# A change to a kernel

A Trainium2 kernel in raw Bass. Each change is traced through the code before it is run; then its result is given, and at the end why.

## The inputs

From the reference program:

~~~python
D_MODEL = 1024
BATCH = 1
SEQ = 1024
DEPTH = 2
DEC_BATCH = 8
DEC_SEQ = 8
PAST_LEN = 512
PAGE_SIZE = 128
N_MIXERS = 2
N_GDN = (DEPTH + 1) // 2
N_NSA = DEPTH // 2
GDN_HEADS = 8
GDN_DK = 128
GDN_DV = 128
GDN_CONV = 4
GDN_CHUNK = 64
GDN_QKV = GDN_HEADS * (2 * GDN_DK + GDN_DV)
GDN_IN = GDN_QKV + GDN_HEADS * GDN_DV + 2 * GDN_HEADS
NSA_HEADS = 16
NSA_KV_GROUPS = 2
NSA_HPG = NSA_HEADS // NSA_KV_GROUPS
NSA_DH = 64
NSA_KV_DIM = NSA_KV_GROUPS * NSA_DH
CMP_LEN = 32
CMP_STRIDE = 16
CMP_HID = 256
SEL_BLOCK = 64
SEL_TOP = 16
WINDOW = 512
Q_BLOCK = 128
NSA_IN = NSA_HEADS * NSA_DH + 6 * NSA_KV_DIM + 3 * NSA_HEADS
D_FF = ((-(-8 * D_MODEL // 3) + 255) // 256) * 256
RMS_EPS = 1e-6
L2_EPS = 1e-6
NEG_BIG = -1e30
kernel_name = 'hybrid_gdn_nsa_decoder_step'
~~~

The reference program's inputs, by name, type and shape:

~~~text
x_prompt: float32 [1, 1024, 1024]
x_sample: float32 [8, 8, 1024]
cache_nsa_kv: float32 [1, 40, 128, 4, 2, 64]
cache_nsa_win: float32 [1, 8, 512, 2, 2, 64]
state_gdn: float32 [1, 8, 8, 128, 128]
state_gdn_conv: float32 [1, 8, 3, 3072]
page_table: int32 [8, 4]
norm1_w: float32 [2, 1024]
norm2_w: float32 [2, 1024]
final_norm_w: float32 [1024]
gdn_w_in: float32 [1, 1024, 4112]
gdn_conv_w: float32 [1, 4, 3072]
gdn_A_log: float32 [1, 8]
gdn_dt_bias: float32 [1, 8]
gdn_norm_w: float32 [1, 128]
gdn_w_out: float32 [1, 1024, 1024]
nsa_w_in: float32 [1, 1024, 1840]
nsa_pe_k: float32 [1, 32, 64]
nsa_pe_v: float32 [1, 32, 64]
nsa_cmp_w1_k: float32 [1, 2048, 256]
nsa_cmp_w2_k: float32 [1, 256, 64]
nsa_cmp_w1_v: float32 [1, 2048, 256]
nsa_cmp_w2_v: float32 [1, 256, 64]
nsa_w_out: float32 [1, 1024, 1024]
ffn_w_in: float32 [2, 1024, 5632]
ffn_w_out: float32 [2, 2816, 1024]
~~~

## The kernel

This version passes the check below. Parts that the changes do not touch are left out, as marked.

~~~python
from contextlib import ExitStack
import numpy as np
import concourse.bass as bass
from concourse import mybir
F32 = mybir.dt.float32
I32 = mybir.dt.int32
ALU = mybir.AluOpType
ACT = mybir.ActivationFunctionType
AX = mybir.AxisListType
ds = bass.ds
P = 128
D = 1024
KD = D // P
TP = 1024
NB, TS = 8, 8
NS = NB * TS
NT = TP + NS
HG = 8
# ... lines 19 to 24 left out
DH = 64
NPG = 4
NPHYS = 40
NCMP = 63
# ... lines 29 to 32 left out
CONST = {}
# ... lines 34 to 39 left out
        CONST[name] = (sum(c.shape[1] for c in cols), a.shape[1])
# ... lines 41 to 76 left out
def open_core(nc, ctx, io):
# ... lines 78 to 82 left out
    def sb(name, cols):
        return ctx.enter_context(nc.sbuf_tensor(name, [P, cols], F32))
    c.ct = sb("consts", NCONST)
# ... lines 86 to 98 left out
    c.ps = ctx.enter_context(nc.psum_tensor("ps", [P, 4096], F32))
# ... lines 100 to 103 left out
def const(c, name):
    o, w = CONST[name]
    return c.ct[:, o:o + w]
def take(c, cols):
    a = c.work[:, c.at:c.at + cols]
    c.at += cols
    assert c.at <= c.W, c.at
    return a
def bank(c, b, n=1):
    return c.ps[:, 512 * b:512 * (b + n)]
# ... lines 114 to 124 left out
def sems(nc, ctx, c, *names):
    c.n += 1
    new = [nc.alloc_semaphore(f"{n}_{c.n}") for n in names]
    c.open_sems += new
    return new
# ... lines 130 to 137 left out
    rows = take(c, 9 * D).rearrange("p (t d) -> p t d", t=9)
# ... lines 139 to 141 left out
        ld, ldc, tr, ev, zero, cpy = sems(nc, ctx, c, "loaded", "consts_loaded", "turned", "evacuated", "zeroed", "zero2")
# ... lines 143 to 242 left out
def out_stage(c, nk, src, rhs, wbuf, wl, issued, p, after=None, back=None):
# ... lines 244 to 247 left out
        mm0, mm1, free0, free1, last, upd, sqd, added, summed, root, inv, done = sems(
            nc, ctx, c, "tile0_done", "tile1_done", "tile0_taken", "tile1_taken", "last_tile_chunk", "last_rows_updated", "rows_squared",
            "squares_added", "squares_summed", "rooted", "inverted", "normed")
# ... lines 251 to 330 left out
HK = KD // 2
HT = NT // 2
SUB = HT // 2
# ... lines 334 to 361 left out
def ffn_stages(c, layer, pre, before, which, after):
# ... lines 363 to 378 left out
    with ExitStack() as ctx:
# ... lines 380 to 383 left out
        mixed, wmix, wstep, mm, av, dv, pv = sems(
            nc, ctx, c, "tokens_mixed", "weights_mixed", "weights_chain", "product_done", "scalar_done", "vector_done", "hidden_multiplied")
        with nc.Block() as block:
# ... lines 387 to 405 left out
            def _(pe):
# ... lines 407 to 410 left out
                def product(a, n, w, t, first):
                    for k in range(HK):
                        ins = pe.matmul(acc(a, n), w[:, k, :], t[:, k, a * SUB:(a + 1) * SUB], start=(first and k == 0), stop=(k == HK - 1),
                                        skip_group_check=True)
# ... lines 415 to 535 left out
def gate_stage(c):
# ... lines 537 to 545 left out
    rows = take(c, 2 * P)
# ... lines 547 to 638 left out
CONV_STEP = 2
# ... lines 640 to 655 left out
E_Q, E_K, E_V = [[(3 * j + m + 1) * UNIT for m in range(3)] for j in range(3)]
# ... lines 657 to 682 left out
        self.X, self.Y, self.Z = [512 * b for b in banks]
def gdn_stage(c):
# ... lines 685 to 708 left out
    A, B, Dp, E0, E1, S = g0.X, g0.Y, g0.Z, g1.X, g1.Y, g1.Z
# ... lines 710 to 717 left out
    def ps(base, g, k, height=None, width=None):
# ... lines 719 to 734 left out
    with ExitStack() as ctx:
        names = ["parked", "states_loaded", "states_stored", "state_out", "rows_loaded"] + [f"w{j}_loaded" for j in range(2)]
        (parked, s0l, sns, sto, gl, *wl) = sems(nc, ctx, c, *names)
        (made, taken, hist, conv, sil, sqd, rooted, nconv, kq, vz, vt) = sems(
            nc, ctx, c, "unit_projected", "unit_taken", "history_set", "conv_done", "activated", "squared",
            "root_ready", "conv_rows_kept", "key_query_ready", "gate_ready", "values_ready")
        (p1, a1, egr, e2d, e2r, ltr, xrd, p2, zfree, scaled) = sems(
            nc, ctx, c, "turned_products", "tail_keys", "decays_from_start", "differences", "decays", "l_ready", "x_begun",
            "query_key", "scores_kept", "keys_scaled")
# ... lines 744 to 751 left out
        (oc, osq, oss, ort, yd, dc, pc, first_step) = sems(
            nc, ctx, c, "o_copied", "o_squared", "o_summed", "o_rooted", "y_done", "vector_chain", "params_copied", "first_conv_chain")
        with nc.Block() as block:
# ... lines 755 to 800 left out
            def _(pe):
# ... lines 802 to 804 left out
                def bank_free(n, u, peeled):
                    if not peeled:
                        pe.wait_ge(taken, n * UNITS_A_HEAD + u - 1)
                    elif u >= 2:
                        pe.wait_ge(taken, u - 1)
# ... lines 810 to 846 left out
                            pe.transpose(ps(g.Z, g, k, width=P), blk(kT, g, k, P), const(c, "ident"))
# ... lines 848 to 850 left out
                            mm = pe.transpose(ps(g.X, g, k, width=P), blk(vT, g, k, P), const(c, "ident"))
# ... lines 852 to 919 left out
                    pe.transpose(ps(gs.Z, gs, 0, width=P), blk(kT, gs, 0, P), const(c, "ident"))
                    pe.transpose(ps(gs.Y, gs, 0, width=P), blk(vT, gs, 0, P), const(c, "ident")).then_inc(s1, 1)
# ... lines 922 to 944 left out
                def recurrence(i, fill):
# ... lines 946 to 948 left out
                    for k in range(NC):
# ... lines 950 to 959 left out
                        pe.matmul(c.ps[:, B:B + P], blk(xt, g, k % 4), tok(bv, g, k % 4), start=True, stop=True,
                                  skip_group_check=True).then_inc(ur, 1)
# ... lines 962 to 964 left out
                        pe.matmul(c.ps[:, Dp:Dp + P], tok(kt, g, k % 4), us, start=True, stop=True,
                                  skip_group_check=True).then_inc(dsr, 1)
# ... lines 967 to 990 left out
            def _(act):
# ... lines 992 to 1030 left out
                def log(n, j, m):
# ... lines 1032 to 1034 left out
                    act.activation(rq[j][:, o:o + cnt], unit_acc(u, m), ACT.Ln, bias=const(c, "eps_dk" if j == 0 else "eps"),
                                   scale=float(P) if j == 0 else 1.0).then_inc(taken, 1)
# ... lines 1037 to 1039 left out
                def head(i, more):
# ... lines 1041 to 1047 left out
                    turn = Turn(events, more)
# ... lines 1049 to 1121 left out
            def _(dve):
# ... lines 1123 to 1127 left out
                def conv_tap(n, j, t, settle, first=False):
# ... lines 1129 to 1141 left out
                    ins = dve.scalar_tensor_tensor(out=ys, in0=sview(of, t, TS), scalar=tap, in1=ys, op0=ALU.mult, op1=ALU.add)
# ... lines 1143 to 1149 left out
                def head(i, more):
                    n_chain = [0]
                    def settle(ins):
                        n_chain[0] += 1
                        ins.then_inc(dc, 1)
                        dve.wait_ge(dc, i * CHAIN + n_chain[0])
                    turn = Turn([(E[2] + CONV_STEP * t, lambda j=j, t=t: conv_tap(i + 1, j, t, settle))
# ... lines 1157 to 1177 left out
                        settle(dve.tensor_tensor(grp(xt, g), mask("ident", g), grp(xt, g), ALU.subtract))
# ... lines 1179 to 1197 left out
                    def scale(g, up):
                        dve.wait_ge(egr, i + 1)
                        dve.tensor_tensor(cols(kT, g, P), cols(kT, g, P), cols(eg, g, P), ALU.mult)
                        dve.tensor_tensor(cols(qT, g, P), cols(qT, g, P), cols(eg, g, P), ALU.mult).then_inc(up, 1)
# ... lines 1202 to 1217 left out
                            settle(dve.tensor_tensor(blk(xt, gs, 0), const(c, "ident")[0:NS, 0:NS], blk(xt, gs, 0), ALU.subtract))
# ... lines 1219 to 1264 left out
                    for b in range(NB):
                        ins = dve.scalar_tensor_tensor(out=sn[:, b * P:(b + 1) * P], in0=s0[:, b * P:(b + 1) * P], scalar=eb[:, b:b + 1],
# ... lines 1267 to 1292 left out
            def _(pool):
# ... lines 1294 to 1310 left out
                def head(i, more):
                    turn = Turn([(E[2], lambda j=j: conv_edges(i + 1, j, False)) for j, E in ((0, E_Q), (1, E_K), (2, E_V))], more)
# ... lines 1313 to 1341 left out
    with ExitStack() as ctx:
        back, tr, ev, st_, ow0, ow1 = sems(nc, ctx, c, "residual_back", "turned", "evacuated", "conv_stored", "out_w0_loaded", "out_w1_loaded")
# ... lines 1344 to 1370 left out
def final_stage(c, before):
    nc, io = c.nc, c.io
    c.at = 0
    rows = take(c, 9 * D).rearrange("p (t d) -> p t d", t=9)
    jobs = [(t, k) for t in range(9) for k in range(KD)]
    with ExitStack() as ctx:
        tr, ev, st_, normed, summed, root, inv = sems(nc, ctx, c, "turned", "evacuated", "rows_stored", "normed", "squares_summed", "rooted",
# ... lines 1378 to 1418 left out
    a.qTf = take(c, HG * NT)
    a.qT = a.qTf.rearrange("p (k t) -> p k t", k=HG)
    a.kvT = take(c, 6 * NT).rearrange("p (k t) -> p k t", k=6)
    a.rows = take(c, 9 * 6 * P).rearrange("p (t f) -> p t f", t=9)
    a.gates = take(c, 9 * 48).rearrange("p (t f) -> p t f", t=9)
    a.kc = take(c, 320)
    a.vcp = take(c, P)
# ... lines 1426 to 1449 left out
def nsa_project(c, a, pre, before):
# ... lines 1451 to 1456 left out
    NQ, NK = HG // 2, 3
    with ExitStack() as ctx:
# ... lines 1459 to 1462 left out
        with nc.Block() as block:
# ... lines 1464 to 1498 left out
            def _(dve):
# ... lines 1500 to 1510 left out
                with dve.Fori(0, NK) as i:
                    for j in range(2):
                        dve.wait_ge(mmd[j], i + (NQ + 1))
                        for o, n, acc in proj_parts(c, 3 * j):
                            dve.tensor_copy(like(kvf[:, ds((i * 2 + j) * NT + o, n)], acc), acc).then_inc(free[j], 1)
    park = nc.dram_tensor("decode_gates", (NS, 48), F32).ap()
    jobs = [(t, k) for t in range(9) for k in range(6)]
    with ExitStack() as ctx:
        gm, gd, tr, ev, gst, vn, st = sems(nc, ctx, c, "gates_multiplied", "gates_done", "turned", "evacuated",
                                               "gates_parked", "new_rows_placed", "rows_stored")
        with nc.Block() as block:
            @block.sync
            def _(sp):
# ... lines 1524 to 1532 left out
                for b in range(NB):
                    for n, k in enumerate((3, 5)):
                        o = (b * 2 + n) * P
                        sp.dma_start(a.vnew[0:TS, o:o + P], a.rows[b * TS:(b + 1) * TS, 8, k * P:(k + 1) * P]).then_inc(vn, 16)
                sp.dma_start(io["out2"][0, 0].rearrange("(t p) k g d -> p t (k g d)", p=P), a.rows[:, 0:8, 0:512]).then_inc(st, 16)
                sp.dma_start(io["out3"][0].rearrange("b t k g d -> (b t) (k g d)"), a.rows[0:NS, 8, 0:512]).then_inc(st, 16)
                sp.dma_start(io["out4"][0, 0].rearrange("(t p) k g d -> p t (k g d)", p=P), a.rows[:, 4:8, 512:768]).then_inc(st, 16)
                for b in range(NB):
                    sp.dma_start(io["out5"][0, b].rearrange("r k g d -> r (k g d)")[PAST - TS:PAST],
                                 a.rows[b * TS:(b + 1) * TS, 8, 512:768]).then_inc(st, 16)
# ... lines 1543 to 1545 left out
            def _(pe):
# ... lines 1547 to 1553 left out
                for n, (t, k) in enumerate(jobs):
# ... lines 1555 to 1557 left out
                    pe.transpose(bank(c, 1 + n % 7)[0:r, 0:P], a.kvT[:, k, t * P:t * P + r], const(c, "ident")).then_inc(tr, 1)
# ... lines 1559 to 1564 left out
            def _(dve):
                for n, (t, k) in enumerate(jobs):
                    dve.wait_ge(tr, n + 1)
                    r = P if t < 8 else NS
                    dve.tensor_copy(a.rows[0:r, t, k * P:(k + 1) * P], bank(c, 1 + n % 7)[0:r, 0:P]).then_inc(ev, 1)
def compress_stage(c, a):
# ... lines 1571 to 1573 left out
    NW = NPAIR // 8
# ... lines 1575 to 1580 left out
    bias = take(c, 4)
    SLOTS = NB * NPG // 2
    ring = c.xnf[:, 0:SLOTS * 256].rearrange("p (s q f) -> p s q f", s=SLOTS, q=2)
# ... lines 1584 to 1588 left out
    with ExitStack() as ctx:
        wl = sems(nc, ctx, c, *[f"w1_piece{q}_loaded" for q in range(PIECES)])
        pgl = sems(nc, ctx, c, *[f"pages{q}_loaded" for q in range(4)])
        pgs = sems(nc, ctx, c, *[f"pool_pages{q}_loaded" for q in range(4)])
        w2l, pel, tr, kept, pm, bc, hd, om, od = sems(
            nc, ctx, c, "w2_loaded", "positions_loaded", "turned", "pairs_kept", "piece_multiplied", "bias_copied",
            "hidden_done", "out_product", "out_copied")
        with nc.Block() as block:
            def fetch_pages(eng, kind, mine, landed):
                for q in range(4):
                    if kind:
                        eng.wait_ge(tr, 5 + 2 * q)
                    for n in mine:
                        hf, slot = n % 2, 4 * q + n // 2
                        page = eng.value_load(c.pages[0:1, q * 8 + n:q * 8 + n + 1], min_val=0, max_val=NPHYS - 1)
                        eng.dma_start(ring[hf * 64:hf * 64 + 64, slot], pool_d[ds(page, 1), kind].rearrange("o t q f -> (o t) q f")).then_inc(
# ... lines 1605 to 1625 left out
            def _(pe):
                def pairs(kind):
                    pe.wait_ge(pel, 32)
                    for n in range(JOBS):
# ... lines 1630 to 1646 left out
                        mm.then_inc(tr, 1)
# ... lines 1648 to 1666 left out
                for g in range(2):
                    for hf in range(2):
                        mm = pe.matmul(bank(c, 4)[g * DH:(g + 1) * DH, 0:NW], w2[:, 0, hf, :], hid[:, g * 2 + hf, :],
# ... lines 1670 to 1673 left out
                pe.wait_ge(od, 1)
                for n in range(9):
                    m, o = (NCMP, 0) if n == 0 else (NCMPS, 64 + 32 * (n - 1))
                    for g in range(2):
                        r = slice(g * DH, g * DH + m) if n == 0 else slice(0, m)
                        for hf in range(2):
                            mm = pe.matmul(bank(c, 4 + n // 4)[r, (n % 4) * P + g * DH:(n % 4) * P + (g + 1) * DH],
# ... lines 1681 to 1683 left out
            def _(dve):
                def phases(g, first, n):
                    return xp[:, g, :, first // NPH:(first + n) // NPH].rearrange("p h m -> p m h")
                def keep_pairs(kind):
                    if kind:
                        dve.wait_ge(pm, PIECES)
                    for n in range(JOBS):
                        dve.wait_ge(tr, kind * JOBS + n + 1)
# ... lines 1692 to 1700 left out
                def keep_bias(kind):
# ... lines 1702 to 1704 left out
                    for n in range(4):
                        ins = dve.tensor_copy(bias[:, n:n + 1], bank(c, n)[:, NW:NW + 1])
                    ins.then_inc(bc, 1)
                dve.memset(a.vcp, 0.0)
                keep_pairs(0)
                keep_bias(0)
                keep_pairs(1)
                dve.wait_ge(om, 1)
                dve.tensor_copy(a.kc, bank(c, 4)[:, 0:NW]).then_inc(od, 1)
                keep_bias(1)
                dve.wait_ge(om, 2)
                for g in range(2):
                    dve.tensor_copy(a.vcp[g * DH:g * DH + NCMP, g * DH:(g + 1) * DH], bank(c, 4)[g * DH:g * DH + NCMP, g * DH:(g + 1) * DH])
                dve.tensor_copy(a.vcs[0:NCMPS, 0:3 * P], bank(c, 4)[0:NCMPS, P:4 * P])
                dve.tensor_copy(a.vcs[0:NCMPS, 3 * P:7 * P], bank(c, 5)[0:NCMPS, :])
                dve.tensor_copy(a.vcs[0:NCMPS, 7 * P:], bank(c, 6)[0:NCMPS, 0:P]).then_inc(od, 1)
            @block.scalar
            def _(act):
                fetch_pages(act, 0, (2, 3, 4), pgl)
                fetch_pages(act, 1, (2, 3, 4), pgl)
                for kind in range(2):
                    act.wait_ge(bc, kind + 1)
                    if kind:
                        act.wait_ge(om, 1)
                    for n in range(4):
                        ins = act.activation(hid[:, n, :], bank(c, n)[:, 0:NW], ACT.Silu, bias=bias[:, n:n + 1])
                    ins.then_inc(hd, 1)
def prompt_attention(c, a):
# ... lines 1733 to 1752 stand in the diff
    def first_block(i):
        return max(0, i - 4)
    def count(k):
        t, kind, i = steps[k]
        return i + 1 if kind == "s" else i + 1 - first_block(i)
    def buf(k, g):
        return probs[steps[k][1]][steps[k][2] % 2][g]
    def slot(k):
        return 2 * (steps[k][2] % 2) + (steps[k][1] == "w")
    def groups(k):
        if steps[k][1] == "c":
# ... lines 1764 to 1813 stand in the diff
                        m = min(512, n * P - o)
# ... lines 1815 to 1876 stand in the diff
                        scores(k)
                    if 3 <= k:
                        products_of(k - 3)
                    if 2 <= k < NK + 2:
                        turns_of(k - 2)
            @block.vector
            def _(dve):
                chain = [0]
                def settle(ins):
                    chain[0] += 1
                    ins.then_inc(cst, 1)
                    dve.wait_ge(cst, chain[0])
                def gates_of(t, i, br):
                    o = t * 3 + i * 48 + br
                    return gates[:, o:o + 25:24]
                def maxima(k):
                    t, kind, i = steps[k]
# ... lines 1894 to 1909 stand in the diff
                    for g in range(2):
                        dve.wait_ge(ex[g], k + 1)
                    if kind == "c":
                        v = pc.rearrange("p i (g n) -> p g i n", g=2)[:, :, :, 0:NCMP]
                        for g in range(2):
                            ins = dve.tensor_reduce(csum[:, g * QT:(g + 1) * QT], v[:, g], AX.X, ALU.add)
                        settle(ins)
                        settle(dve.reciprocal(csum, csum))
                        settle(dve.tensor_tensor(ccoef.rearrange("p (g i) -> p g i", g=2), csum.rearrange("p (g i) -> p g i", g=2),
                                                 a.gates[:, 0:QT, t * 3:t * 3 + 25:24].rearrange("p i g -> p g i"), ALU.mult))
                        dve.tensor_tensor(ccoef[:, 0:QT + 1:QT], ccoef[:, 0:QT + 1:QT], const(c, "row_has_cmp").to_broadcast([P, 2]),
                                          ALU.mult).then_inc(cf, 1)
                    else:
                        settle(dve.reciprocal(rc[slot(k)], rsum[slot(k)]))
# ... lines 1924 to 1942 stand in the diff
                        maxima(k)
                    if 1 <= k <= NK:
                        coefficients(k - 1)
                    if 2 <= k:
                        keep(k - 2)
            @block.scalar
            def _(act):
                def exps(k):
                    t, kind, i = steps[k]
                    for g in range(2):
                        act.wait_ge(mx[g], k + 1)
                        if kind == "c":
                            v = pc[:, :, g * DH:g * DH + NCMP]
# ... lines 1956 to 1983 stand in the diff
                    t, kind, i = steps[k]
                    pool.wait_ge(cf, k + 1)
                    if kind == "c":
                        for g in range(2):
                            v = pc[:, :, g * DH:g * DH + NCMP]
                            ins = pool.tensor_tensor(v, v, ccoef[:, g * QT:(g + 1) * QT].rearrange("p (i o) -> p i o", o=1).to_broadcast([P, QT, NCMP]),
# ... lines 1990 to 1996 stand in the diff
    nc, io = c.nc, c.io
    SK = PAST + TS
    spare = a.rows.rearrange("p t f -> p (t f)")
    ring = [spare[:, n * 1024:(n + 1) * 1024].rearrange("p (n f) -> p n f", n=NPG) for n in range(6)]
    kv, wn = ring[0:3], ring[3:6]
    c.at = a.free
    kT = take(c, 2 * PAST)
    qb, knew, kcb, vcb, vnb = [[take(c, n) for _ in range(2)] for n in (NS, 2 * TS, 32, P, 2 * P)]
    pts = [take(c, 512) for _ in range(3)]
    small = [take(c, 12) for _ in range(2)]
    nmax, rsum, rc, coef = [[t[:, 3 * n:3 * n + 3] for t in small] for n in range(4)]
    ob = [take(c, P) for _ in range(2)]
    dead = a.kvT[:, 0:2, :].rearrange("p k t -> p (k t)")
    NPB = 2 * SK + NCMPS
    pb = [dead[:, n * NPB:(n + 1) * NPB] for n in range(2)]
    pool_d = io["cache_nsa_kv"][0].rearrange("n p k g d -> n p (k g d)")
    win_d = io["cache_nsa_win"][0].rearrange("b (n p) k g d -> b p n (k g d)", p=P)
    BL = [("s", n, 128 * n, P) for n in range(4)] + [("s", 4, PAST, TS)]
    BL += [("w", n, SK + TS + 128 * n, P) for n in range(4)] + [("w", 4, SK, TS)] + [("c", 0, 2 * SK, NCMPS)]
    GR = [BL[0:4], BL[4:8], BL[8:11]]
    S0, WNEW, W0, C0 = 1024, 2048 - TS, 2048, 1536 + 64
    RANGE = [(C0, 2 * SK, NCMPS), (S0, 0, SK), (WNEW, SK, SK)]
    with ExitStack() as ctx:
        kl = sems(nc, ctx, c, *[f"pages{n}_loaded" for n in range(3)])
        wl = sems(nc, ctx, c, *[f"window{n}_loaded" for n in range(3)])
        kt_, ktc, qc, sc, mk, mx, ex, cf, tr, ev, ev2, pv, cb, ot, od, vc = sems(
            nc, ctx, c, "keys_turned", "keys_copied", "inputs_copied", "scores_done", "masked", "maxima_ready", "probs_ready", "coefficients",
            "probs_turned", "turned_kept", "last_turned_kept", "outputs_done", "combined", "out_turned", "out_kept", "combine_chain")
        with nc.Block() as block:
            @block.gpsimd
            def _(pool):
                for b in range(NB):
                    if b >= 3:
                        pool.wait_ge(pv, b - 2)
                    for n in range(NPG):
                        page = pool.value_load(c.pages[0:1, b * NPG + n:b * NPG + n + 1], min_val=0, max_val=NPHYS - 1)
                        pool.dma_start(kv[b % 3][:, n, :], pool_d[ds(page, 1), :, 256:512].rearrange("o p f -> p (o f)")).then_inc(kl[b % 3], 16)
# ... lines 2034 to 2040 left out
            def _(pe):
                def keys(b):
# ... lines 2043 to 2046 left out
                    for n in range(NPG):
                        pe.transpose(bank(c, 0)[:, n * P:(n + 1) * P], kv[b % 3][:, n, 0:P], const(c, "ident"))
                    for n in range(NPG):
                        mm = pe.transpose(bank(c, 1)[:, n * P:(n + 1) * P], wn[b % 3][:, n, 0:P], const(c, "ident"))
                    mm.then_inc(kt_, 1)
                def scores(b):
                    q, kn, kc = qb[b % 2], knew[b % 2], kcb[b % 2]
                    if b:
                        pe.wait_ge(ex, b)
                    pe.wait_ge(ktc, b + 1)
                    pe.wait_ge(qc, b + 1)
                    pe.nop(nofuse=True)
                    for n, o in enumerate((S0, W0)):
                        for g in range(2):
                            r = slice(g * DH, (g + 1) * DH)
                            pe.matmul(c.ps[r, o:o + PAST], q[r, :], kT[r, n * PAST:(n + 1) * PAST], start=True, stop=True)
                    for g in range(2):
                        r = slice(g * DH, (g + 1) * DH)
                        pe.matmul(c.ps[r, S0 + PAST:S0 + SK], q[r, :], kn[r, 0:TS], start=True, stop=True)
                        pe.matmul(c.ps[r, WNEW:WNEW + TS], q[r, :], kn[r, TS:2 * TS], start=True, stop=True)
                        mm = pe.matmul(c.ps[r, C0:C0 + NCMPS], q[r, :], kc[r, 0:NCMPS], start=True, stop=True)
                    mm.then_inc(sc, 1)
                def turn(b, x):
                    for m, (kind, n, col, w) in enumerate(GR[x]):
                        mm = pe.transpose(bank(c, 5 + x % 2)[0:w, m * P:(m + 1) * P], pb[b % 2][:, col:col + w], const(c, "ident"))
                    mm.then_inc(tr, 1)
                def products(b, x):
                    for m, (kind, n, col, w) in enumerate(GR[x]):
                        br = "csw".index(kind)
                        for g in range(2):
                            r = slice(g * DH, (g + 1) * DH)
                            if kind == "c":
                                v = vcb[b % 2][0:NCMPS, r]
                            elif n == 4:
                                o = "sw".index(kind) * P + g * DH
                                v = vnb[b % 2][0:TS, o:o + DH]
                            else:
                                v = (kv if kind == "s" else wn)[b % 3][:, n, P + g * DH:P + (g + 1) * DH]
                            mm = pe.matmul(bank(c, 7)[r, br * DH:(br + 1) * DH], pts[x][0:w, m * P + g * DH:m * P + (g + 1) * DH], v,
                                           start=(n == 0), stop=(n == 4 or kind == "c"), skip_group_check=True)
                    return mm
                def out_turned(b):
                    pe.wait_ge(cb, b + 1)
                    pe.nop(nofuse=True)
                    pe.transpose(bank(c, 6)[:, 0:P], ob[b % 2], const(c, "ident")).then_inc(ot, 1)
                keys(0)
                scores(0)
                for b in range(NB):
                    if b + 1 < NB:
                        keys(b + 1)
                    pe.wait_ge(ex, b + 1)
# ... lines 2098 to 2101 left out
                    if b >= 2:
                        pe.wait_ge(od, b - 1)
# ... lines 2104 to 2116 left out
                    products(b, 2).then_inc(pv, 1)
                    if b:
                        out_turned(b - 1)
                pe.wait_ge(od, NB - 1)
                out_turned(NB - 1)
            @block.vector
            def _(dve):
# ... lines 2124 to 2133 left out
                def maxima(b):
# ... lines 2135 to 2138 left out
                    for br, (o, _, n) in enumerate(RANGE):
                        dve.tensor_reduce(nmax[b % 2][:, br:br + 1], c.ps[:, o:o + n], AX.X, ALU.max, negate=True).then_inc(mx, 1)
                def keep(b, x):
                    dve.wait_ge(tr, 3 * b + x + 1)
                    if b:
                        dve.wait_ge(pv, b)
                    ws = [w for *_, w in GR[x]]
                    lo = 0
                    while lo < len(ws):
                        hi = lo
                        while hi < len(ws) and ws[hi] == ws[lo]:
                            hi += 1
                        ins = dve.tensor_copy(pts[x][0:ws[lo], lo * P:hi * P], bank(c, 5 + x % 2)[0:ws[lo], lo * P:hi * P])
                        lo = hi
                    ins.then_inc(ev, 1)
                def coefficients(b):
                    n = b % 2
                    dve.wait_ge(ex, b + 1)
                    dve.reciprocal(rc[n], rsum[n]).then_inc(cf, 1)
                    dve.wait_ge(cf, 2 * b + 1)
                    dve.tensor_tensor(coef[n], rc[n], a.sgates[:, b * 3:b * 3 + 3], ALU.mult).then_inc(cf, 1)
                def combine(b):
# ... lines 2161 to 2163 left out
                    dve.wait_ge(cf, 2 * b + 2)
# ... lines 2165 to 2167 left out
                    dve.tensor_scalar(o[:, 0:DH], acc[:, 0:DH], coef[n][:, 0:1], None, ALU.mult).then_inc(vc, 1)
# ... lines 2169 to 2175 left out
                    dve.tensor_copy(o[:, DH:P], o[:, 0:DH]).then_inc(cb, 1)
                def keep_output(b):
# ... lines 2178 to 2180 left out
                    dve.tensor_copy(xo[DH:P], bank(c, 6)[DH:P, NS:P].rearrange("p (h t) -> p h t", h=HG)).then_inc(od, 1)
# ... lines 2182 to 2196 left out
            def _(act):
                def keys(b):
# ... lines 2199 to 2201 left out
                    act.activation(kT, c.ps[:, 0:1024], ACT.Copy).then_inc(ktc, 1)
                def exps(b):
                    n = b % 2
                    if b >= 2:
                        act.wait_ge(ev2, b - 1)
                        act.wait_ge(cf, 2 * b - 2)
                    act.wait_ge(mx, 3 * b + 3)
                    for br, (o, d, w) in enumerate(RANGE):
                        ins = act.activation(pb[n][:, d:d + w], c.ps[:, o:o + w], ACT.Exp, bias=nmax[n][:, br:br + 1],
                                             accum_out=rsum[n][:, br:br + 1])
                    ins.then_inc(ex, 1)
                def keep_last(b):
# ... lines 2214 to 2216 left out
                    for m, (_, _, _, w) in enumerate(GR[2]):
                        ins = act.activation(pts[2][0:w, m * P:(m + 1) * P], bank(c, 5)[0:w, m * P:(m + 1) * P], ACT.Copy)
# ... lines 2219 to 2227 left out
def nsa_layer(c, pre, before):
# ... lines 2229 to 2237 left out
    def src(m, j):
# ... lines 2239 to 2281 left out
~~~

## The check

Each version is built for the chip and then run in the instruction-level simulator with its race detector on. The run must end, and the outputs must be finite and agree with the reference within bounds. A version can fail by a data race, a semaphore race, a deadlock, NaN or inf, wrong values, a read of memory that it has not written, or a refusal by the build. The simulator fills memory that was never written with NaN and refuses most reads of bytes that still belong to an earlier tile. The race detector takes semaphore waits and drains, with what follows from them, as order. Queue order serves between TensorE's matmuls and transposes, except in the row-tile case below; on another engine it does not order a compute instruction's write after an earlier compute instruction's read, whatever the distance. It also counts as data races, when nothing orders them, two engines on one PSUM bank and 32-partition quadrant, reads included; two matmuls from different row tiles of one tiling mode into one bank and quadrant; and two Pool instructions in which different Q7 cores both read or both write the same 16 partitions, the cores being counted from each operand's start partition. A wait on an engine's compute instruction covers its earlier compute instructions. Most reads of SBUF or PSUM bytes last written under another tensor's name are refused, padding included.

## Change 1, to the kernel above

~~~diff
--- before.py
+++ after.py
@@ -1733,20 +1733,26 @@
     nc = c.nc
     c.at = a.free
     QT = TP // P
-    steps = []
+    BF16 = mybir.dt.bfloat16
+    steps = [(0, "c", None)]
     for t in range(HG):
-        steps.append((t, "c", None))
         for i in range(QT):
-            steps += [(t, "s", i), (t, "w", i)]
+            steps.append((t, "s", i))
+            if i == 2 and t + 1 < HG:
+                steps.append((t + 1, "c", None))
+            steps.append((t, "w", i))
     NK = len(steps)
+    step_of_c = {t: k for k, (t, kind, i) in enumerate(steps) if kind == "c"}
     dead = a.kvT[:, 0:2, :].rearrange("p k t -> p (k t)")
-    pts = [dead[:, n * 512:(n + 1) * 512] for n in range(3)]
-    low = dead[:, 1536:1536 + 3 * P // 2].bitcast(mybir.dt.bfloat16)
-    ident_low, causal_low, far_low = [low[:, n * P:(n + 1) * P] for n in range(3)]
+    RING = 4
+    pts = [dead[:, n * 512:(n + 1) * 512] for n in range(RING)]
+    low = [a.rows[:, n, 2 * P:3 * P].bitcast(BF16) for n in range(4)]
+    ident_low, causal_low, far_low = low[0][:, 0:P], low[0][:, P:2 * P], low[1][:, 0:P]
+    cmp_low = [low[2 + x][:, 0:4 * NCMP] for x in range(2)]
     probs = {"s": [[take(c, TP) for g in range(2)] for _ in range(2)], "w": [[take(c, 5 * P) for g in range(2)] for _ in range(2)]}
     pc = a.rows[:, 0:QT, 4 * P:5 * P]
-    pct = a.rows[:, 0:QT, 0:P]
-    small = take(c, 8 * 2 * 4 + 3 * 16)
+    pcts = [a.rows[:, 0:QT, n * P:(n + 1) * P] for n in range(2)]
+    small = take(c, 4 * 16 + 3 * 16)
     nmax, rsum, rc, coef = [[small[:, 16 * n + 2 * m:16 * n + 2 * m + 2] for m in range(8)] for n in range(4)]
     cmax, csum, ccoef = [small[:, 64 + 16 * n:64 + 16 * (n + 1)] for n in range(3)]
     gates = a.gates.rearrange("p t f -> p (t f)")
@@ -1764,50 +1770,79 @@
             return [[(i, None) for i in range(4 * x, 4 * x + 4)] for x in range(2)]
         bl = [(n, g) for n in range(count(k)) for g in range(2)]
         return [bl[x:x + 4] for x in range(0, len(bl), 4)]
-    TAKER = {0: "v", 1: "v", 2: "a", 3: "a"}
-    turns, kept_v, kept_a = {}, {}, {}
-    nt = nv = na = 0
+    held, freed_by = {}, {}
+    user = [None, None]
+    for k in range(NK):
+        if steps[k][1] != "c" and count(k) > 4:
+            held[k] = (0, 1)
+        else:
+            held[k] = (min((0, 1), key=lambda b: -1 if user[b] is None else user[b]),)
+        freed_by[k] = sorted({user[b] for b in held[k] if user[b] is not None})
+        for b in held[k]:
+            user[b] = k
+    def scores_at(k, g):
+        return c.ps[:, 1024 * g + 512 * held[k][0]:1024 * (g + 1)]
+    order, ring_of, keeper, kept_count = {}, {}, {}, {}
+    taken = {"v": 0, "a": 0}
+    by_order = []
+    nring = 0
     for k in range(NK):
         for x in range(len(groups(k))):
-            nt += 1
-            turns[k, x] = nt
-            if TAKER[x] == "v":
-                nv += 1
-                kept_v[k, x] = nv
-            else:
-                na += 1
-                kept_a[k, x] = na
+            order[k, x] = len(by_order)
+            keeper[k, x] = "va"[len(by_order) % 2]
+            by_order.append((k, x))
+            taken[keeper[k, x]] += 1
+            kept_count[k, x] = taken[keeper[k, x]]
+            if steps[k][1] != "c":
+                ring_of[k, x] = nring
+                nring += 1
+    def turn_bank(k, x):
+        return bank(c, 4 + order[k, x] % 3)
+    def ring(k, x):
+        return pts[ring_of[k, x] % RING]
+    scaled_by_scalar = {}
+    for k in range(NK):
+        scaled_by_scalar[k] = sum(steps[m][1] == "w" for m in range(k + 1))
     with ExitStack() as ctx:
-        low_ready, sc0, sc1, mx0, mx1, ex0, ex1, cst, cf, scaled, tr, kv, ka, unit, od = sems(
+        low_ready, sc0, sc1, mx0, mx1, ex0, ex1, cst, cf, scaled, wscaled, tr, kv, ka, multiplied, od = sems(
             nc, ctx, c, "masks_ready", "scores0_done", "scores1_done", "maxima0_ready", "maxima1_ready", "probs0_ready", "probs1_ready",
-            "chain", "coefficients", "probs_scaled", "group_turned", "group_kept_vector", "group_kept_scalar", "unit_multiplied", "output_kept")
+            "chain", "coefficients", "probs_scaled", "window_probs1_scaled", "group_turned", "group_kept_vector", "group_kept_scalar",
+            "group_multiplied", "output_kept")
         sc, mx, ex = (sc0, sc1), (mx0, mx1), (ex0, ex1)
         with nc.Block() as block:
             @block.tensor
             def _(pe):
+                def bank_free(k, g):
+                    for m in freed_by[k]:
+                        if steps[m][1] == "c":
+                            pe.wait_ge(mx[g], m + 1)
+                        else:
+                            pe.wait_ge(ex[g], m + 1)
                 def scores(k):
                     t, kind, i = steps[k]
                     if kind == "c":
-                        if k:
-                            for g in range(2):
-                                pe.wait_ge(ex[g], k)
+                        for g in range(2):
+                            bank_free(k, g)
+                            for x in range(2):
+                                pe.matmul(scores_at(k, g)[:, x * 4 * NCMP:(x + 1) * 4 * NCMP], ident_low, cmp_low[x], start=(x == 0), stop=False,
+                                          skip_group_check=True)
                         pe.nop(nofuse=True)
                         for i in range(QT):
                             for g in range(2):
                                 r = slice(g * DH, (g + 1) * DH)
-                                mm = pe.matmul(c.ps[:, 1024 * g + i * NCMP:1024 * g + (i + 1) * NCMP],
-                                               a.qTf[r, t * NT + i * P:t * NT + (i + 1) * P], a.kc[r, 0:NCMP], start=True, stop=True)
+                                mm = pe.matmul(scores_at(k, g)[:, i * NCMP:(i + 1) * NCMP],
+                                               a.qTf[r, t * NT + i * P:t * NT + (i + 1) * P], a.kc[r, 0:NCMP], start=False, stop=True,
+                                               skip_group_check=True)
                                 if i == QT - 1:
                                     mm.then_inc(sc[g], 1)
                         return
                     w0 = 0 if kind == "s" else first_block(i)
                     n = count(k)
                     for g in range(2):
-                        pe.wait_ge(ex[g], k)
-                        pe.matmul(c.ps[:, 1024 * g + (n - 1) * P:1024 * g + n * P], ident_low, causal_low, start=True, stop=False,
-                                  skip_group_check=True)
+                        bank_free(k, g)
+                        pe.matmul(scores_at(k, g)[:, (n - 1) * P:n * P], ident_low, causal_low, start=True, stop=False, skip_group_check=True)
                         if kind == "w" and i >= 4:
-                            pe.matmul(c.ps[:, 1024 * g:1024 * g + P], ident_low, far_low, start=True, stop=False, skip_group_check=True)
+                            pe.matmul(scores_at(k, g)[:, 0:P], ident_low, far_low, start=True, stop=False, skip_group_check=True)
                     pe.nop(nofuse=True)
                     tile = 2 if kind == "s" else 4
                     for o in range(0, n * P, 512):
@@ -1815,62 +1850,50 @@
                         masked = o + m == n * P or (kind == "w" and i >= 4)
                         for g in range(2):
                             r = slice(g * DH, (g + 1) * DH)
-                            mm = pe.matmul(c.ps[:, 1024 * g + o:1024 * g + o + m], a.qTf[r, t * NT + i * P:t * NT + (i + 1) * P],
+                            mm = pe.matmul(scores_at(k, g)[:, o:o + m], a.qTf[r, t * NT + i * P:t * NT + (i + 1) * P],
                                            a.kvT[r, tile, w0 * P + o:w0 * P + o + m], start=not masked, stop=True, skip_group_check=True)
                             if o + m == n * P:
                                 mm.then_inc(sc[g], 1)
-                def turn(k, x):
-                    t, kind, i = steps[k]
-                    if x == 0:
-                        pe.wait_ge(scaled, k + 1)
-                        pe.nop(nofuse=True)
-                    for m, (n, g) in enumerate(groups(k)[x]):
-                        if kind == "c":
-                            src = pc[:, n, :]
-                        else:
-                            src = buf(k, g)[:, n * P:(n + 1) * P]
-                        mm = pe.transpose(bank(c, 4 + x % 3)[:, m * P:(m + 1) * P], src, const(c, "ident"))
-                    mm.then_inc(tr, 1)
-                def group_ready(k, x):
-                    if TAKER[x] == "v":
-                        pe.wait_ge(kv, kept_v[k, x])
+                def group_kept(k, x):
+                    if keeper[k, x] == "v":
+                        pe.wait_ge(kv, kept_count[k, x])
                     else:
-                        pe.wait_ge(ka, kept_a[k, x])
+                        pe.wait_ge(ka, kept_count[k, x])
                 def turns_of(k):
                     t, kind, i = steps[k]
-                    if kind == "s" and i == 0:
-                        for x in range(2):
-                            group_ready(k - 1, x)
-                    for x in range(min(3, len(groups(k)))):
-                        turn(k, x)
+                    pe.wait_ge(scaled, k + 1)
                     if kind == "w":
-                        pe.matmul(bank(c, 7)[:, 0:P], a.vcp, pct[:, i, :], start=False, stop=False, skip_group_check=True)
-                def products(k, x):
-                    t, kind, i = steps[k]
-                    w0 = 0 if kind == "s" else first_block(i)
-                    col = 3 if kind == "s" else 5
-                    group_ready(k, x)
+                        pe.wait_ge(wscaled, scaled_by_scalar[k])
+                        if i == 0:
+                            for x in range(2):
+                                group_kept(step_of_c[t], x)
                     pe.nop(nofuse=True)
-                    last = x == len(groups(k)) - 1
-                    for m, (n, g) in enumerate(groups(k)[x]):
-                        f = slice(g * DH, (g + 1) * DH)
-                        mm = pe.matmul(bank(c, 7)[f, 0:P], a.rows[:, w0 + n, col * P + g * DH:col * P + (g + 1) * DH],
-                                       pts[x % 3][:, m * P:(m + 1) * P], start=(kind == "s" and n == 0),
-                                       stop=(kind == "w" and n == count(k) - 1), skip_group_check=True)
-                    if last and kind == "w":
-                        mm.then_inc(unit, 1)
+                    for x, gr in enumerate(groups(k)):
+                        if order[k, x] >= 3:
+                            group_kept(*by_order[order[k, x] - 3])
+                        for m, (n, g) in enumerate(gr):
+                            src = pc[:, n, :] if kind == "c" else buf(k, g)[:, n * P:(n + 1) * P]
+                            mm = pe.transpose(turn_bank(k, x)[:, m * P:(m + 1) * P], src, const(c, "ident"))
+                        mm.then_inc(tr, 1)
+                    if kind == "w":
+                        pe.matmul(bank(c, 7)[:, 0:P], a.vcp, pcts[t % 2][:, i, :], start=False, stop=False, skip_group_check=True)
                 def products_of(k):
                     t, kind, i = steps[k]
                     if kind == "c":
                         return
-                    if kind == "s" and k > 2:
+                    if kind == "s" and t * QT + i:
                         pe.wait_ge(od, t * QT + i)
-                    for x in range(min(3, len(groups(k)))):
-                        products(k, x)
-                    if len(groups(k)) > 3:
+                    w0 = 0 if kind == "s" else first_block(i)
+                    col = 3 if kind == "s" else 5
+                    for x, gr in enumerate(groups(k)):
+                        group_kept(k, x)
                         pe.nop(nofuse=True)
-                        turn(k, 3)
-                        products(k, 3)
+                        for m, (n, g) in enumerate(gr):
+                            f = slice(g * DH, (g + 1) * DH)
+                            mm = pe.matmul(bank(c, 7)[f, 0:P], a.rows[:, w0 + n, col * P + g * DH:col * P + (g + 1) * DH],
+                                           ring(k, x)[:, m * P:(m + 1) * P], start=(kind == "s" and n == 0),
+                                           stop=(kind == "w" and n == count(k) - 1), skip_group_check=True)
+                        mm.then_inc(multiplied, 1)
                 pe.wait_ge(low_ready, 1)
                 for k in range(NK + 3):
                     if k < NK:
@@ -1894,16 +1917,13 @@
                     for g in range(2):
                         dve.wait_ge(sc[g], k + 1)
                         if kind == "c":
-                            s = c.ps[:, 1024 * g:1024 * g + QT * NCMP]
-                            o, _ = CONST["cmp_add0"]
-                            settle(dve.tensor_tensor(s, s, c.ct[:, o:o + QT * NCMP], ALU.add))
-                            s3 = s.rearrange("p (i n) -> p i n", i=QT)
+                            s3 = scores_at(k, g)[:, 0:QT * NCMP].rearrange("p (i n) -> p i n", i=QT)
                             m = cmax[:, g * QT:(g + 1) * QT]
                             settle(dve.tensor_reduce(m, s3, AX.X, ALU.max, negate=True))
                             dve.tensor_tensor(pc[:, :, g * DH:g * DH + NCMP], s3, m.rearrange("p (i o) -> p i o", o=1).to_broadcast([P, QT, NCMP]),
                                               ALU.add).then_inc(mx[g], 1)
                         else:
-                            dve.tensor_reduce(nmax[slot(k)][:, g:g + 1], c.ps[:, 1024 * g:1024 * g + count(k) * P], AX.X, ALU.max,
+                            dve.tensor_reduce(nmax[slot(k)][:, g:g + 1], scores_at(k, g)[:, 0:count(k) * P], AX.X, ALU.max,
                                               negate=True).then_inc(mx[g], 1)
                 def coefficients(k):
                     t, kind, i = steps[k]
@@ -1924,19 +1944,24 @@
                         dve.tensor_tensor(coef[slot(k)], rc[slot(k)], gates_of(t, i, 1 if kind == "s" else 2), ALU.mult).then_inc(cf, 1)
                 def keep(k):
                     for x, gr in enumerate(groups(k)):
-                        if TAKER[x] != "v":
+                        if keeper[k, x] != "v":
                             continue
-                        dve.wait_ge(tr, turns[k, x])
+                        dve.wait_ge(tr, order[k, x] + 1)
                         n = len(gr) * P
                         if steps[k][1] == "c":
-                            out = pct[:, 4 * x:4 * x + 4, :]
-                            ins = dve.tensor_copy(out, bank(c, 4 + x % 3).rearrange("p (i n) -> p i n", i=4))
+                            out = pcts[steps[k][0] % 2][:, 4 * x:4 * x + 4, :]
+                            ins = dve.tensor_copy(out, turn_bank(k, x).rearrange("p (i n) -> p i n", i=4))
                         else:
-                            ins = dve.tensor_copy(pts[x % 3][:, 0:n], bank(c, 4 + x % 3)[:, 0:n])
+                            if ring_of[k, x] >= RING:
+                                dve.wait_ge(multiplied, ring_of[k, x] - RING + 1)
+                            ins = dve.tensor_copy(ring(k, x)[:, 0:n], turn_bank(k, x)[:, 0:n])
                         ins.then_inc(kv, 1)
                 dve.tensor_copy(ident_low, const(c, "ident"))
                 dve.tensor_copy(causal_low, const(c, "causal_add"))
                 dve.tensor_copy(far_low, const(c, "far_add"))
+                for x in range(2):
+                    o, _ = CONST[f"cmp_add{4 * x}"]
+                    dve.tensor_copy(cmp_low[x], c.ct[:, o:o + 4 * NCMP])
                 dve.memset(pc[:, :, :].rearrange("p i (g n) -> p i g n", g=2)[:, :, :, NCMP:DH], 0.0).then_inc(low_ready, 1)
                 for k in range(NK + 2):
                     if k < NK:
@@ -1956,28 +1981,42 @@
                             act.activation(v, v, ACT.Exp).then_inc(ex[g], 1)
                         else:
                             n = count(k) * P
-                            act.activation(buf(k, g)[:, 0:n], c.ps[:, 1024 * g:1024 * g + n], ACT.Exp, bias=nmax[slot(k)][:, g:g + 1],
+                            act.activation(buf(k, g)[:, 0:n], scores_at(k, g)[:, 0:n], ACT.Exp, bias=nmax[slot(k)][:, g:g + 1],
                                            accum_out=rsum[slot(k)][:, g:g + 1]).then_inc(ex[g], 1)
+                def scale(k):
+                    if steps[k][1] != "w":
+                        return
+                    act.wait_ge(cf, k + 1)
+                    n = count(k) * P
+                    act.activation(buf(k, 1)[:, 0:n], buf(k, 1)[:, 0:n], ACT.Copy, scale=coef[slot(k)][:, 1:2]).then_inc(wscaled, 1)
+                def keep(k):
+                    for x, gr in enumerate(groups(k)):
+                        if keeper[k, x] != "a":
+                            continue
+                        act.wait_ge(tr, order[k, x] + 1)
+                        n = len(gr) * P
+                        if steps[k][1] == "c":
+                            out = pcts[steps[k][0] % 2][:, 4 * x:4 * x + 4, :]
+                            ins = act.activation(out, turn_bank(k, x).rearrange("p (i n) -> p i n", i=4), ACT.Copy)
+                        else:
+                            if ring_of[k, x] >= RING:
+                                act.wait_ge(multiplied, ring_of[k, x] - RING + 1)
+                            ins = act.activation(ring(k, x)[:, 0:n], turn_bank(k, x)[:, 0:n], ACT.Copy)
+                        ins.then_inc(ka, 1)
                 def output(k):
                     t, kind, i = steps[k]
                     if kind == "w":
-                        act.wait_ge(unit, t * QT + i + 1)
+                        act.wait_ge(multiplied, ring_of[k, len(groups(k)) - 1] + 1)
                         act.activation(c.xn[:, t, i * P:(i + 1) * P], bank(c, 7)[:, 0:P], ACT.Copy).then_inc(od, 1)
                 for k in range(NK + 3):
                     if k < NK:
                         exps(k)
-                    last_in = 3 <= k and len(groups(k - 3)) > 3 and steps[k - 3][1] != "c"
-                    if last_in:
-                        act.wait_ge(tr, turns[k - 3, 3])
-                        gr = groups(k - 3)[3]
-                        act.activation(pts[0][:, 0:len(gr) * P], bank(c, 4)[:, 0:len(gr) * P], ACT.Copy).then_inc(ka, 1)
+                    if 1 <= k <= NK:
+                        scale(k - 1)
                     if 3 <= k:
                         output(k - 3)
                     if 2 <= k < NK + 2:
-                        for x, gr in enumerate(groups(k - 2)):
-                            if x == 2:
-                                act.wait_ge(tr, turns[k - 2, x])
-                                act.activation(pts[2][:, 0:len(gr) * P], bank(c, 6)[:, 0:len(gr) * P], ACT.Copy).then_inc(ka, 1)
+                        keep(k - 2)
             @block.gpsimd
             def _(pool):
                 for k in range(NK):
@@ -1990,7 +2029,7 @@
                                                      ALU.mult)
                     else:
                         n = count(k) * P
-                        for g in range(2):
+                        for g in range(2 if kind == "s" else 1):
                             ins = pool.tensor_scalar(buf(k, g)[:, 0:n], buf(k, g)[:, 0:n], coef[slot(k)][:, g:g + 1], None, ALU.mult)
                     ins.then_inc(scaled, 1)
 def sample_attention(c, a):
~~~

### Trace

1. The diff, in order.
- Steps: compressed step ("c") of head t+1 now sits between s2 and w2 of head t.
- Buffers: `pts` grows to four 512-column slots in `dead`; the bf16 masks move to `a.rows` block 2, rows 0..3; `pcts` takes blocks 0 and 1; `small` keeps its size.
- Bookkeeping: `held`/`freed_by` split each g's score banks (0,1 and 2,3). `order` rotates banks 4..6, `keeper` alternates vector and scalar, `ring_of` numbers the non-c groups.
- PE: compressed masks come by matmul, waits become `bank_free`, turns and products are regrouped, `multiplied` replaces `unit`.
- Vector: mask add removed, two mask casts added. Scalar: `scale` for window g=1, `keep`. Pool: window g=0 only.

2. Space. `dead` has 2*1088 = 2176 columns and the ring needs 2048. `small` was 64+48 = 112 and remains 64+48. Each `low[n]` is 128 fp32 = 256 bf16; two 128-column masks fill low[0], far uses half of low[1], and 4*63 = 252 fits low[2] and low[3]. Products read only `a.rows` blocks 3 and 5, `pc` is block 4, and blocks 0, 1 and 2 are disjoint from these. Their old contents went to DRAM from the projection block, and sample attention overwrites `spare`.

3. Names. `CONST[f"cmp_add{4 * x}"]` asks for cmp_add0 and cmp_add4. The defining lines are left out. The removed line sliced `o:o + QT * NCMP` from cmp_add0, which fits per-block constants of 63 columns, cmp_add4 beginning at +252. The unseen name is not proved.

4. Compressed scores. `start=(x == 0)` clears bits for the bank × quadrants and writes 0:252. The second mask, start False, finds clear bits at 252:504 and overwrites. The q·k matmuls add with start False. 504 columns stay in one 512-column bank, as the Trainium skill's PSUM page requires of one output and its bits. Each g uses one row tile in its own banks, so different row tiles never meet in a bank; the mask matmul uses all rows. Masking in bf16 is a 1:1 identity product of finite values, and a fully masked row is removed later by `row_has_cmp`.

5. Score banks by hand. k=0 (c): half 0. k=1 (s0): half 1. k=2 (w0): half 0, `freed_by` [0], wait `mx[g] >= 1`. k=3 (s1): half 1, waits `ex[g] >= 2`. A step with count>4 holds both and waits for both users. Could `mx` be too weak after a c step? It is attached to the `tensor_tensor` that reads `s3` last; the scalar engine then reads only `pc`. For s and w, `ex` follows both the maximum and the exponential. Last trip: w7 (count 5) holds both and frees s7. In w7, far lands at 0:128 and causal at 512:640, different banks, so neither start clears the other.

6. Small slots. `slot` repeats after four steps at least. Does the vector engine overwrite `coef` while scalar `scale` still reads it? `coefficients(k)` follows `maxima(k+1)`, whose `sc` wait covers PE `scores(k+1)`, issued after `turns_of(k-2)`. Thus `turns_of(k-4)` has waited `scaled` and, for a window, `wscaled`. `nmax` is covered by the vector wait on `ex`, `rsum` by scalar's wait on `mx`.

7. Probability buffers. w0 is step 2 and w2 step 7; s1 is 3 and s3 is 8; elsewhere the distance is four. `exps(k)` waits `mx`, hence `sc` of k, hence the transposes through k-3. In `scale`, scalar reads its own exponential: `cf >= k+1` follows the vector's wait on both `ex`, closing the same-engine read after write. Pool writes g=0 and scalar g=1, and PE waits `scaled >= k+1` plus `wscaled >= scaled_by_scalar[k]`, which counts windows through k. A per-partition scale is an operand that the ScalarE page allows; its handling for Copy is not spelled out there.

8. Early c step. c1 at k=6 rewrites `pc`, `cmax`, `csum`, `ccoef`. Its `sc` wait covers `turns_of(3)`, so the c0 transposes and pool's scaling are complete. Pads at columns 63 and 127 remain zero, since all writers use NCMP columns. `pcts[1]` is written while head 0 reads `pcts[0]`; for c2, the `tr` wait covers every head-0 vcp matmul issued earlier.

9. Transpose banks. Orders 0,1 are c0, 2 is s0 and 3 is w0; w0 returns to bank 4 and waits for order 0's keeper. A four-group step waits at x=3 for its own x=0. Counts rise in issue order on each keeper, as both walk k then x. The wait has no nop after it, but it protects only the PSUM write; the sources were waited for before the nop.

10. Ring and deadlock. Entry r waits `multiplied >= r-3`, meaning entries 0..r-4 are consumed: exactly the slot's last user. Ring 4 waits 1. For a four-group step starting at r, its last keep waits for `multiplied >= r`, all from earlier steps. PE runs `products_of(k-1)` before `turns_of(k)` in the same trip, so those increments do not depend on this keep. `products_of(m-3)` needs keeps issued by scalar and vector in their trip m-1, which need only PE trip m-1. `scores(m)` needs at most `ex` of m-1, likewise reachable. The final drain trips, NK to NK+2, are covered by the loop limits.

11. s2's products occur in trip 8 and w2's vcp matmul in trip 9, so the s start precedes it even with c inserted. Window products come in trip 10, and `output` waits for the last window group's `multiplied`. The next s waits `od >= t*QT+i`. For t=0,i=0 no wait is needed; for t=1,i=0 it is 8. The `pcts` keep is awaited at each head's w0 through `step_of_c[t]`, before the nop.

12. Startup and neighbours. All five mask copies precede the memset that raises `low_ready`, so its completion covers them, and PE waits for it before any trip. Each of `tr`, `multiplied`, `kv`, `ka`, `wscaled` has one producing engine, so no wait can be met by another engine's increment.

13. Weighing. No ordering fault was found. The riskiest new access is scalar's in-place scaling of `buf(k, 1)`, closed by `act.wait_ge(cf, k + 1)` before and `pe.wait_ge(wscaled, scaled_by_scalar[k])` after. Remaining doubt lies in the unseen cmp_add4 name and Copy's scale operand. The forecast is a pass.

Verdict before the run: it passes the check (chance of passing: 85 in 100).

### Result

The version passed the check. It also gave the right result on a Trainium2 chip.

## Why change 1 passed

A near version failed with a data race:

~~~text
PsumBankConflict: PSUM bank conflict (core 0): Activation READ(ps) and the earlier PE WRITE(ps) both use PSUM bank 7, partitions 0-31, and nothing orders them: the earlier instruction is PE instruction #5477 and engine Activation is only synchronized with PE instructions through #5476.
Prior Instruction I-7390 :  PE Matmult out=[dt.float32@ps_set+3584:[[4096, 64], [1, 128]]] in=[dt.float32@work_set+9216:[[32900, 128], [1, 128]], dt.float32@work_set+15872:[[32900, 128], [1, 64]]] start_tensor_calc=False stop_tensor_calc=True tile_size=(128, 64) tile_position=(0, 0) 
[cut]
~~~

From that version to this one:

~~~diff
--- before.py
+++ after.py
@@ -1805,8 +1805,8 @@
         scaled_by_scalar[k] = sum(steps[m][1] == "w" for m in range(k + 1))
     with ExitStack() as ctx:
-        low_ready, sc0, sc1, mx0, mx1, ex0, ex1, cst, cf, scaled, wscaled, tr, kv, ka, multiplied, unit, od = sems(
+        low_ready, sc0, sc1, mx0, mx1, ex0, ex1, cst, cf, scaled, wscaled, tr, kv, ka, multiplied, od = sems(
             nc, ctx, c, "masks_ready", "scores0_done", "scores1_done", "maxima0_ready", "maxima1_ready", "probs0_ready", "probs1_ready",
             "chain", "coefficients", "probs_scaled", "window_probs1_scaled", "group_turned", "group_kept_vector", "group_kept_scalar",
-            "group_multiplied", "unit_multiplied", "output_kept")
+            "group_multiplied", "output_kept")
         sc, mx, ex = (sc0, sc1), (mx0, mx1), (ex0, ex1)
         with nc.Block() as block:
@@ -1825,5 +1825,5 @@
                             bank_free(k, g)
                             for x in range(2):
-                                pe.matmul(scores_at(k, g)[:, x * 4 * NCMP:(x + 1) * 4 * NCMP], ident_low, cmp_low[x], start=True, stop=False,
+                                pe.matmul(scores_at(k, g)[:, x * 4 * NCMP:(x + 1) * 4 * NCMP], ident_low, cmp_low[x], start=(x == 0), stop=False,
                                           skip_group_check=True)
                         pe.nop(nofuse=True)
@@ -1895,6 +1895,4 @@
                                            stop=(kind == "w" and n == count(k) - 1), skip_group_check=True)
                         mm.then_inc(multiplied, 1)
-                    if kind == "w":
-                        pe.nop(nofuse=True).then_inc(unit, 1)
                 pe.wait_ge(low_ready, 1)
                 for k in range(NK + 3):
@@ -2009,5 +2007,5 @@
                     t, kind, i = steps[k]
                     if kind == "w":
-                        act.wait_ge(unit, t * QT + i + 1)
+                        act.wait_ge(multiplied, ring_of[k, len(groups(k)) - 1] + 1)
                         act.activation(c.xn[:, t, i * P:(i + 1) * P], bank(c, 7)[:, 0:P], ACT.Copy).then_inc(od, 1)
                 for k in range(NK + 3):
~~~

The easiest place to break is the hand-over of bank 7. PE sums all products of a block there and scalar `output` reads it. The version puts `mm.then_inc(multiplied, 1)` on the last matmul of each group, and `output` waits `act.wait_ge(multiplied, ring_of[k, len(groups(k)) - 1] + 1)`, the last window group. The PSUM page says that an increment on the matmul fires on completion and that matmuls complete in program order, so the group's earlier matmuls are covered too.

The near version had `pe.nop(nofuse=True).then_inc(unit, 1)` after the matmuls, and scalar waited on `unit`. By the same page a nop waits only until earlier instructions are dispatched. The message agrees: Activation is synchronized only through #5476, while nothing orders the read after PE #5477, which writes bank 7, at +3584 = 7*512. The printed write has stop set and covers 64 partitions from partition 0 by 128 columns, which fits the g=0 product of a window's last block. The decisive rule stands on the skill page, and the message shows the checker applying it.

The other risks close in code: `start=(x == 0)` keeps the first mask's bits, `bank_free` guards the score banks, and the ring wait frees exactly the slot's last user.

The trace in hindsight. The forecast was right. Step 11 decided it, with "`output` waits for the last window group's `multiplied`", though it does not say why an increment on the matmul matters; step 13 ranked scalar's in-place scaling as riskier. Step 7 is false in "elsewhere the distance is four": w1 is step 4 and w3 step 9, s2 is 5 and s4 is 10, so those are five too; four remains the minimum and its conclusion stands. The other counts hold. Step 3 rested on left-out lines for cmp_add4, and step 7 left Copy's scale operand open; the pass and the right chip result settle both.

To carry over. When a change moves the signal that hands a PSUM bank from PE to a reader, check that the increment sits on the last matmul into that bank or on a later matmul or transpose, and not on a nop behind it with no covering wait or drain between, and that the reader's count names that instruction.
